# Re-timing the DRAM round trips in the retention and gMLP evacuation generators, and moving the initial-state split

A Trainium2 kernel in Tile, reviewed for correctness before it was run.

## The reference

~~~python
import math
import jax, jax.numpy as jnp
from jax import lax
import numpy as np
D_MODEL = 2048
BATCH = 1
SEQ = 256
DEPTH = 2
DEC_BATCH = 1
DEC_SEQ = 32
PAST_LEN = 128
CHUNK = 64
H_R = 8
DK = D_MODEL // 16
DV = D_MODEL // 8
QKW = H_R * DK
RV = H_R * DV
D_MLP = D_MODEL
G_MLP = 8
DG = D_MLP // G_MLP
GMLP_CHUNK = 128
ROPE_BASE = 10000.0
EPS = 1e-6
IN_SIZES = (QKW, QKW, RV, RV, D_MLP, D_MLP, D_MLP, D_MODEL, D_MODEL)
N_IN = QKW * 2 + RV * 2 + D_MLP * 3 + D_MODEL * 2
kernel_name = "retention_gmlp_gated_stream_step"
def _split_points():
    pts, acc = [], 0
    for s in IN_SIZES[:-1]:
        acc += s
        pts.append(acc)
    return pts
def rmsnorm(x, g):
    xf = x.astype(jnp.float32)
    y = xf * lax.rsqrt(jnp.mean(xf * xf, axis=-1, keepdims=True) + EPS)
    return (y * g.astype(jnp.float32)).astype(x.dtype)
def layernorm(x, g, b):
    xf = x.astype(jnp.float32)
    mu = jnp.mean(xf, axis=-1, keepdims=True)
    var = jnp.mean(jnp.square(xf - mu), axis=-1, keepdims=True)
    y = (xf - mu) * lax.rsqrt(var + EPS)
    return (y * g.astype(jnp.float32) + b.astype(jnp.float32)).astype(x.dtype)
def head_groupnorm(o):
    of = o.astype(jnp.float32)
    mu = jnp.mean(of, axis=-1, keepdims=True)
    var = jnp.mean(jnp.square(of - mu), axis=-1, keepdims=True)
    return ((of - mu) * lax.rsqrt(var + EPS)).astype(o.dtype)
def rotary(x, pos):
    half = DK // 2
    inv_freq = 1.0 / (ROPE_BASE ** (jnp.arange(half, dtype=jnp.float32) / half))
    ang = pos.astype(jnp.float32)[:, None] * inv_freq[None, :]
    cos = jnp.cos(ang)[None, :, None, :].astype(x.dtype)
    sin = jnp.sin(ang)[None, :, None, :].astype(x.dtype)
    x1, x2 = x[..., :half], x[..., half:]
    return jnp.concatenate([x1 * cos - x2 * sin, x1 * sin + x2 * cos], axis=-1)
def retention(q, k, v, s0, L):
    B, S, H, _ = q.shape
    nc = S // L
    dt = q.dtype
    log_gamma = jnp.log(1.0 - 2.0 ** (-5.0 - jnp.arange(H, dtype=jnp.float32)))
    idx = jnp.arange(L, dtype=jnp.float32)
    dist = jnp.abs(idx[:, None] - idx[None, :])
    intra_decay = jnp.exp(log_gamma[:, None, None] * dist[None]).astype(dt)
    q_dec = jnp.exp(log_gamma[None, :] * (idx[:, None] + 1.0))[..., None].astype(dt)
    k_dec = jnp.exp(log_gamma[None, :] * (L - 1.0 - idx[:, None]))[..., None].astype(dt)
    chunk_dec = jnp.exp(log_gamma * L)[None, :, None, None]
    def to_chunks(t):
        return jnp.moveaxis(t.reshape(B, nc, L, H, t.shape[-1]), 1, 0)
    qc, kc, vc = to_chunks(q), to_chunks(k), to_chunks(v)
    def step(state, inp):
        qi, ki, vi = inp
        scores = jnp.einsum('bihd,bjhd->bhij', qi, ki) * intra_decay[None]
        intra = jnp.einsum('bhij,bjhe->bihe', scores, vi)
        cross = jnp.einsum('bihd,bhde->bihe', qi * q_dec, state)
        new_state = (chunk_dec.astype(state.dtype) * state
                     + jnp.einsum('bjhd,bjhe->bhde', ki * k_dec, vi)).astype(state.dtype)
        return new_state, intra + cross
    s_fin, out = lax.scan(step, s0, (qc, kc, vc))
    out = jnp.moveaxis(out, 0, 1).reshape(B, S, H, v.shape[-1])
    return out, s_fin
def spatial_gate(u, vn, ws, ws_b):
    B, S, _ = u.shape
    L = GMLP_CHUNK if S >= GMLP_CHUNK else S
    ncg = S // L
    i = jnp.arange(L)
    mask = (i[:, None] // CHUNK) >= (i[None, :] // CHUNK)
    w = jnp.where(mask[None], ws[:, :L, :L], 0.0).astype(vn.dtype)
    vr = vn.reshape(B, ncg, L, G_MLP, DG)
    bias = jnp.transpose(ws_b[:, :L])[None, None, :, :, None].astype(vn.dtype)
    s = jnp.einsum('gij,bcjgd->bcigd', w, vr) + bias
    return u * s.reshape(B, S, D_MLP)
def mixer_layer(x, s0, pos, ret_chunk, norm_g, w_in, ws, ws_b, ln_g, ln_b,
                w_ret_out, w_mlp_out, w_o):
    B, S, _ = x.shape
    h = rmsnorm(x, norm_g)
    z = h @ w_in
    q, k, v, gr, u, vm, gm, ar, am = jnp.split(z, _split_points(), axis=-1)
    q = rotary(q.reshape(B, S, H_R, DK), pos)
    k = rotary(k.reshape(B, S, H_R, DK), pos) * (DK ** -0.5)
    v = v.reshape(B, S, H_R, DV)
    o, s_new = retention(q, k, v, s0, ret_chunk)
    o = head_groupnorm(o).reshape(B, S, RV)
    r_branch = (jax.nn.silu(gr) * o) @ w_ret_out
    u = jax.nn.gelu(u, approximate=False)
    vn = layernorm(jax.nn.gelu(vm, approximate=False), ln_g, ln_b)
    m = spatial_gate(u, vn, ws, ws_b)
    m_branch = (jax.nn.silu(gm) * m) @ w_mlp_out
    merged = jax.nn.sigmoid(ar) * r_branch + jax.nn.sigmoid(am) * m_branch
    return x + merged @ w_o, s_new, vn
def setup_inputs(seed: int = 0) -> dict:
    key = jax.random.key(seed)
    ks = jax.random.split(key, 14)
    f32 = jnp.float32
    nrm = lambda k, shape, scale: jax.random.normal(k, shape, f32) * scale
    return {
        "x_prompt": nrm(ks[0], (BATCH, SEQ, D_MODEL), 1.0),
        "x_sample": nrm(ks[1], (DEC_BATCH, DEC_SEQ, D_MODEL), 1.0),
        "state_ret": nrm(ks[2], (DEPTH, DEC_BATCH, H_R, DK, DV), 0.5),
        "norm_g": 1.0 + nrm(ks[3], (DEPTH, D_MODEL), 0.02),
        "w_in": nrm(ks[4], (DEPTH, D_MODEL, N_IN), D_MODEL ** -0.5),
        "ws": nrm(ks[5], (DEPTH, G_MLP, GMLP_CHUNK, GMLP_CHUNK), GMLP_CHUNK ** -0.5),
        "ws_b": 1.0 + nrm(ks[6], (DEPTH, G_MLP, GMLP_CHUNK), 0.1),
        "ln_g": 1.0 + nrm(ks[7], (DEPTH, D_MLP), 0.02),
        "ln_b": nrm(ks[8], (DEPTH, D_MLP), 0.01),
        "w_ret_out": nrm(ks[9], (DEPTH, RV, D_MODEL), RV ** -0.5),
        "w_mlp_out": nrm(ks[10], (DEPTH, D_MLP, D_MODEL), D_MLP ** -0.5),
        "w_o": nrm(ks[11], (DEPTH, D_MODEL, D_MODEL), D_MODEL ** -0.5),
        "final_g": 1.0 + nrm(ks[12], (D_MODEL,), 0.02),
    }
def reference(x_prompt, x_sample, state_ret, norm_g, w_in, ws, ws_b, ln_g, ln_b,
              w_ret_out, w_mlp_out, w_o, final_g):
    b_p, s_p = x_prompt.shape[0], x_prompt.shape[1]
    s_s = x_sample.shape[1]
    pos_p = jnp.arange(s_p)
    pos_s = PAST_LEN + jnp.arange(s_s)
    hp, hs = x_prompt, x_sample
    st_p, st_s, v_s = [], [], []
    for l in range(DEPTH):
        w_l = (norm_g[l], w_in[l], ws[l], ws_b[l], ln_g[l], ln_b[l],
               w_ret_out[l], w_mlp_out[l], w_o[l])
        s0 = jnp.zeros((b_p, H_R, DK, DV), hp.dtype)
        hp, sp, _ = mixer_layer(hp, s0, pos_p, CHUNK, *w_l)
        hs, ss, vs = mixer_layer(hs, state_ret[l], pos_s, s_s, *w_l)
        st_p.append(sp)
        st_s.append(ss)
        v_s.append(vs)
    y_prompt = rmsnorm(hp, final_g)
    y_sample = rmsnorm(hs, final_g)
    new_state_ret_prompt = jnp.stack(st_p)
    new_state_ret_sample = jnp.stack(st_s)
    new_gmlp_v_sample = jnp.stack(v_s)
    return (y_prompt, y_sample, new_state_ret_prompt, new_state_ret_sample, new_gmlp_v_sample)
_drawn_inputs = setup_inputs
def setup_inputs(seed=0):
    import zlib
    import numpy as np
    out = dict(_drawn_inputs(seed))
    spreads = {}
    factors = {'ln_g': 7.794, 'ln_b': 15.597, 'final_g': 8.454}
    for name, (base, spread) in spreads.items():
        noise = np.random.default_rng([zlib.crc32(name.encode()), seed]).standard_normal(out[name].shape)
        drawn = base * np.exp(spread * noise) if base else spread * noise
        out[name] = __import__('jax').numpy.asarray(drawn.astype(out[name].dtype))
    for name, factor in factors.items():
        out[name] = (out[name] * factor).astype(out[name].dtype)
    return out
~~~

## The kernel before

This version passed the check below.

~~~python
from contextlib import ExitStack
import numpy as np
import concourse.bass as bass
import concourse.tile as tile
from concourse import mybir
from concourse._compat import with_exitstack
F32 = mybir.dt.float32
F32R = mybir.dt.float32r
I32 = mybir.dt.int32
AF = mybir.ActivationFunctionType
ALU = mybir.AluOpType
P = 128
DM = 2048
DEPTH = 2
TP = 256
TS = 32
T = TP + TS
PAST = 128
NK = DM // P
NPR = DM // 256
H = 8
DK = 128
EPS = 1e-6
BLK = (0, 128, 160)
TOK = ((0, 128), (1, 128), (2, 32))
Q0, K0, V0, GR0, U0, VM0, GM0, AR0, AM0 = 0, 4, 8, 16, 24, 32, 40, 48, 56
W_RET, W_MLP, W_O = 64, 72, 80
NPAIRS = 88
KP = 4
NPC = NK // KP
LOOK = 3
WARM = 10
RAW = 4
@with_exitstack
def trunk(ctx: ExitStack, tc: tile.TileContext, a, o):
    nc = tc.nc
    V, S, PE = nc.vector, nc.scalar, nc.tensor
    sb = ctx.enter_context(tc.tile_pool(name="sb", bufs=1))
    psw = ctx.enter_context(tc.tile_pool(name="psw", bufs=2, space=bass.MemoryType.PSUM))
    psx = ctx.enter_context(tc.tile_pool(name="psx", bufs=4, space=bass.MemoryType.PSUM))
    dr = ctx.enter_context(tc.tile_pool(name="dr", bufs=1, space=bass.MemoryType.DRAM))
    ctx.enter_context(tc.manual_schedule())
    def st(shape, tag, dt=F32, bufs=1):
        return sb.tile(shape, dt, tag=tag, name=tag, bufs=bufs)
    def aux():
        return psx.tile([P, 512], F32, tag="aux", name="aux")
    xs = dr.tile([P, NK, T], F32, name="xs", tag="xs")
    ident = st([P, P], "ident")
    ones = st([P, 4], "ones")
    cos = st([P, T], "cos")
    sin = st([P, T], "sin")
    kdec = st([P, H, 3], "kdec")
    qdec = st([P, H, TS], "qdec")
    ng = st([P, DEPTH, NK], "ng")
    fg = st([P, NK], "fg")
    zero = st([P, P], "wsr", bufs=2)
    qdh = [st([P, P], f"qdh{i}", F32R) for i in range(2)]
    qdl = [st([P, P], f"qdl{i}", F32R) for i in range(2)]
    w2s = [st([P, P], f"w2s{i}", F32R) for i in range(2)]
    mvl = st([P, 3, 2], "mvl")
    rst = st([P, 3], "rstok")
    def load(dst, src):
        nc.sync.dma_start(out=dst, in_=src)
    def rsqrt(src, n, tag):
        v = st([P, n], tag + "v", bufs=2)
        V.tensor_scalar(out=v, in0=src, scalar1=EPS, scalar2=None, op0=ALU.add)
        return newton(v, n, tag)
    def newton(v, n, tag, wide=None):
        y = st([P, n], tag + "y", bufs=2)
        t = st([P, n], tag + "t", bufs=2)
        V.tensor_scalar(out=t.bitcast(I32), in0=v.bitcast(I32), scalar1=1, scalar2=None,
                        op0=ALU.logical_shift_right)
        V.tensor_scalar(out=y.bitcast(I32), in0=t.bitcast(I32), scalar1=-1, scalar2=0x5F3759DF,
                        op0=ALU.mult, op1=ALU.add)
        for i in range(3):
            V.scalar_tensor_tensor(out=t, in0=y, scalar=-0.5, in1=y, op0=ALU.mult, op1=ALU.mult)
            V.tensor_tensor(out=t, in0=t, in1=v, op=ALU.mult)
            if i == 2 and wide is not None:
                shape = [P, n, wide.shape[2]]
                V.scalar_tensor_tensor(out=wide, in0=t.unsqueeze(2).to_broadcast(shape), scalar=1.5,
                                       in1=y.unsqueeze(2).to_broadcast(shape), op0=ALU.add, op1=ALU.mult)
                return wide
            V.scalar_tensor_tensor(out=y, in0=t, scalar=1.5, in1=y, op0=ALU.add, op1=ALU.mult)
        return y
    def to_hi(src, hi):
        S.copy(out=hi, in_=src)
    def to_lo(src, hi, lo):
        V.tensor_tensor(out=lo, in0=src, in1=hi.bitcast(F32), op=ALU.subtract)
    def mm3(out, lh, ll, rh, rl, start=True, stop=True):
        PE.matmul(out, lh, rh, start=start, stop=False)
        PE.matmul(out, lh, rl, start=False, stop=False)
        PE.matmul(out, ll, rh, start=False, stop=stop)
    HALF = slice(64, 128)
    ODD = (slice(32, 64), slice(96, 128))
    def fourfold(x):
        z4 = st([P, 2, P], "z4")
        S.copy(out=z4.rearrange("p j (r t) -> p j r t", r=4),
               in_=x[:, :, TP:T].unsqueeze(2).to_broadcast([P, 2, 4, TS]))
        return z4
    class Set:
        def __init__(self, phys):
            self.phys = phys
            self.hi, self.lo = [None] * NPR, [None] * NPR
        def alloc(self, c):
            self.hi[c] = st([P, 2, T], f"{self.phys}h{c}", F32R)
            self.lo[c] = st([P, 2, T], f"{self.phys}l{c}", F32R)
            return self.hi[c], self.lo[c]
    state = {}
    def prep_hi(hs, c, x, g):
        hi, lo = hs.alloc(c)
        for jj in range(2):
            kt = 2 * c + jj
            S.activation(out=hi[:, jj], in_=x[:, jj], func=AF.Copy, scale=g[:, kt:kt + 1])
    def prep_lo(hs, c, x, g):
        hi, lo = hs.hi[c], hs.lo[c]
        for jj in range(2):
            kt = 2 * c + jj
            V.scalar_tensor_tensor(out=lo[:, jj], in0=x[:, jj], scalar=g[:, kt:kt + 1],
                                   in1=hi[:, jj].bitcast(F32), op0=ALU.mult, op1=ALU.subtract)
    def add_sq(c, x):
        if c == 0:
            state["acc2"] = st([P, 2, T], "acc2")
            S.activation(out=state["acc2"], in_=x, func=AF.Square)
            yield
        else:
            sq = st([P, 2, T], "z", bufs=3)
            S.activation(out=sq, in_=x, func=AF.Square)
            yield
            V.tensor_tensor(out=state["acc2"], in0=state["acc2"], in1=sq, op=ALU.add)
    def rs_gen(last=None):
        acc = state["acc2"][:, 0]
        parts = [acc]
        if last is None:
            V.tensor_tensor(out=acc, in0=acc, in1=state["acc2"][:, 1], op=ALU.add)
            x4 = st([P, P], "wsr", bufs=2)
            V.tensor_copy(out=x4.rearrange("p (r t) -> p r t", r=4),
                          in_=acc[:, TP:T].unsqueeze(1).to_broadcast([P, 4, TS]))
            yield
            yield
        else:
            parts.append(last)
        p = aux()
        PE.matmul(p[:, 0:3], ident, ones[:, 1:4], start=True, stop=False)
        for n, x in enumerate(parts):
            for b in range(3):
                t = x4 if b == 2 and last is None else x[:, BLK[b]:BLK[b] + P]
                PE.matmul(p[:, b:b + 1], t, ones[:, 0:1],
                          start=False, stop=(n == len(parts) - 1 and b == 2))
        v = st([P, 3], "rsv")
        V.tensor_scalar(out=v, in0=p[:, 0:3], scalar1=1.0 / DM, scalar2=EPS, op0=ALU.mult, op1=ALU.add)
        yb = newton(v, 3, "rs", st([P, 3, P], "z", bufs=3))
        yield
        yield
        p = aux()
        PE.matmul(p[:, 0:128], yb[:, 0], ident, start=True, stop=True)
        PE.matmul(p[:, 128:256], yb[:, 1], ident, start=True, stop=True)
        PE.matmul(p[:, 256:288], yb[:, 2], ident[:, 96:128], start=True, stop=True)
        if last is not None:
            state["rs"] = p[:, 0:T]
        else:
            rs = st([P, T], "rsb")
            S.copy(out=rs, in_=p[:, 0:T])
            S.copy(out=rst, in_=yb[:, :, 0])
            yield
            state["rs"] = rs
            cr, sr = st([P, T], "cosr"), st([P, T], "sinr")
            V.tensor_tensor(out=cr, in0=cos, in1=rs, op=ALU.mult)
            V.tensor_tensor(out=sr, in0=sin, in1=rs, op=ALU.mult)
            state["cr"], state["sr"] = cr, sr
    def bc2(x):
        return x.unsqueeze(1).to_broadcast([P, 2, T])
    def scaled(ps, tag="z", bufs=3):
        z = st([P, 2, T], tag, bufs=bufs)
        V.tensor_tensor(out=z, in0=ps[:, :, 0:T], in1=bc2(state["rs"]), op=ALU.mult)
        return z
    def put_tokens(zt, src):
        V.transpose(out=zt[:, :, 0:8], in_=src[:, :, 0:TP].rearrange("p j (b t) -> p j b t", t=TS))
        V.transpose(out=zt[:, :, 8:12], in_=src[:, :, TP:T].unsqueeze(2).to_broadcast([P, 2, 4, TS]))
    def write_blocks(zt):
        zd = dr.tile([24, 32, 4, 32], F32, name="zd", tag="zd", bufs=3)
        for q in range(4):
            load(zd[:, :, q].rearrange("x t c -> t x c"), zt[32 * q:32 * q + 32])
        return zd
    def read_blocks(zd, dst):
        load(dst, zd.rearrange("(y b) t a c -> (b t) y (a c)", b=4))
    def write_tokens(zt):
        return write_blocks(zt.rearrange("p j b c -> p (j b) c"))
    def read_tokens(zd, dst):
        read_blocks(zd, dst.rearrange("p j b c -> p (j b) c"))
    def halves2(p):
        return p.rearrange("p (j c) -> p j c", j=2)
    def evac_vm(l, c, ps):
        if state.get("vml") != l:
            state["vml"] = l
            state["bst"] = st([P, 3, NPR, 6], "bst")
        bst = state["bst"]
        zt = st([P, 2, 12, TS], "zt")
        put_tokens(zt, ps)
        zd = write_tokens(zt)
        yield
        yield
        if c == 0:
            state["vmt"] = st([P, NPR, 2, 3, P], "vmacc")
        vmt = state["vmt"]
        read_tokens(zd, vmt[:, c])
        yield
        yield
        while "rs" not in state:
            yield
        for b in range(3):
            S.activation(out=vmt[:, c, :, b], in_=vmt[:, c, :, b], func=AF.Gelu, scale=rst[:, b:b + 1])
        yield
        for b in range(3):
            V.bn_stats(out=bst[:, b, c], in_=vmt[:, c, :, b])
        if c == NPR - 1:
            for b in range(3):
                V.bn_aggr(out=mvl[:, b], in_=bst[:, b].rearrange("p a s -> p (a s)"))
            state["ln"] = rsqrt(mvl[:, :, 1], 3, "ln")
    def load_sgu(l, g):
        if g == NPR:
            return
        lg, lb = st([P, 416], "c0", bufs=2)[:, 0:256], st([P, 256], "c1", bufs=2)
        load(lg, a["ln_g"][l, g].partition_broadcast(P))
        load(lb, a["ln_b"][l, g].partition_broadcast(P))
        bs = st([P, 384], "wh", bufs=2)[:, 0:T]
        load(bs, a["ws_b"][l, g].partition_broadcast(P))
        wr = st([P, P], "wsr", bufs=2)
        load(wr, a["ws"][l, g])
        wq = st([P, TS], "wsq", bufs=2)
        load(wq, a["ws_s"][l, g])
        state["sgu", g] = (lg, lb, bs, wr, wq)
    def sgu_gen(l, g):
        if g == 0:
            load_sgu(l, 0)
        lg, lb, bs, wr, wq = state.pop(("sgu", g))
        while "ln" not in state:
            yield
        if g == 0:
            yield
        vmt, r = state["vmt"], state["ln"]
        if g == NPR - 1:
            state.pop("ln")
        V.memset(wr[64:128, 0:64], 0.0)
        w2 = st([P, 2, P], "wsp", F32R)
        to_hi(wr, w2[:, 0])
        wsk = st([P, TS], "wsk", F32R, bufs=2)
        to_hi(wq, wsk)
        for b in range(3):
            x = vmt[:, g, :, b]
            V.scalar_tensor_tensor(out=x, in0=x, scalar=mvl[:, b, 0:1], in1=halves2(lg),
                                   op0=ALU.subtract, op1=ALU.mult)
            V.scalar_tensor_tensor(out=x, in0=x, scalar=r[:, b:b + 1], in1=halves2(lb),
                                   op0=ALU.mult, op1=ALU.add)
            if b == 0:
                yield
                to_lo(wr, w2[:, 0], w2[:, 1])
                for q in ODD:
                    to_lo(wq[q], wsk[q], wsk[q])
        yield
        vh, vl = st([P, 2, 3, P], "vh", F32R, bufs=2), st([P, 2, 2, P], "vl", F32R, bufs=2)
        to_hi(vmt[:, g], vh)
        load(halves2(o["gv"][l, :, g * 256:g * 256 + 256]), vmt[0:TS, g, :, 2])
        load_sgu(l, g + 1)
        yield
        to_lo(vmt[:, g, :, 0:2], vh[:, :, 0:2], vl)
        to_lo(vmt[HALF, g, :, 2], vh[HALF, :, 2], vh[HALF, :, 2])
        yield
        while ("u", g) not in state:
            yield
        sg = st([P, 2, T], "rqh")
        ps_ = aux()
        for d in range(2):
            p = aux().rearrange("p (b h i) -> p b h i", b=2, h=2)
            for b in range(2):
                PE.matmul(p[:, b], vh[:, d, b], w2, start=True, stop=False)
                PE.matmul(p[:, b, 0], vl[:, d, b], w2[:, 0], start=False, stop=True)
            PE.matmul(ps_[:, d * TS:d * TS + TS], vh[:, d, 2], wsk, start=True, stop=True)
            x = sg[:, d, 0:TP].rearrange("p (b i) -> p b i", b=2)
            V.tensor_tensor(out=x, in0=p[:, :, 1], in1=bs[:, 0:TP].rearrange("p (b i) -> p b i", b=2), op=ALU.add)
            V.tensor_tensor(out=x, in0=p[:, :, 0], in1=x, op=ALU.add)
        V.tensor_tensor(out=sg[:, :, TP:T], in0=ps_[:, 0:2 * TS].rearrange("p (d i) -> p d i", d=2),
                        in1=bs[:, TP:T].unsqueeze(1).to_broadcast([P, 2, TS]), op=ALU.add)
        V.tensor_tensor(out=sg, in0=sg, in1=state.pop(("u", g)), op=ALU.mult)
        state["s", g] = sg
    def evac_u(l, g, ps):
        z = scaled(ps, "zu", 2)
        S.activation(out=z, in_=z, func=AF.Gelu)
        yield
        state["u", g] = z
    def evac_gm(l, g, ps):
        z = scaled(ps)
        S.activation(out=z, in_=z, func=AF.Silu)
        yield
        while ("s", g) not in state:
            yield
        V.tensor_tensor(out=z, in0=z, in1=state.pop(("s", g)), op=ALU.mult)
        hi, lo = state["mg"].alloc(g)
        to_hi(z, hi)
        yield
        to_lo(z, hi, lo)
    def evac_am(l, c, ps):
        z = scaled(ps)
        S.activation(out=z, in_=z, func=AF.Sigmoid)
        state["sig", c] = z
        return
        yield
    SIG = (("rqh", 1), ("rql", 1), ("rkh", 1), ("rkl", 1), ("zu", 2), ("zu", 2), ("z", 3), ("z", 3))
    def evac_ar(l, c, ps):
        z = scaled(ps, *SIG[c])
        S.activation(out=z, in_=z, func=AF.Sigmoid)
        state["sig", c] = z
        return
        yield
    def evac_mlp(l, c, ps):
        if c == 0:
            t = st([P, 8 * 768], "vmacc")
            n = NPR * 2 * T
            state["acc"] = t[:, 0:n].rearrange("p (c j t) -> p c j t", c=NPR, j=2)
            state["rows"] = t[:, n:n + 1536].rearrange("p (n j b c) -> p n j b c", n=2, j=2, b=3)
        V.tensor_tensor(out=state["acc"][:, c], in0=ps[:, :, 0:T], in1=state.pop(("sig", c)), op=ALU.mult)
        return
        yield
    def rotary(ps, tag, key):
        cr, sr = state["cr"], state["sr"]
        r = st([P, 2, T], "zu", bufs=2)
        t = st([P, 2, T], "z", bufs=3)
        V.tensor_tensor(out=r, in0=ps[:, :, 0:T], in1=bc2(cr), op=ALU.mult)
        bh = [64, 2, T]
        V.tensor_tensor(out=t[0:64], in0=ps[64:128, :, 0:T],
                        in1=sr[64:128].unsqueeze(1).to_broadcast(bh), op=ALU.mult)
        yield
        V.tensor_tensor(out=t[64:128], in0=ps[0:64, :, 0:T],
                        in1=sr[0:64].unsqueeze(1).to_broadcast(bh), op=ALU.mult)
        V.tensor_tensor(out=r, in0=r, in1=t, op=ALU.add)
        hi, lo = st([P, 2, T], tag + "h", F32R), st([P, 2, T], tag + "l", F32R)
        to_hi(r, hi)
        yield
        to_lo(r, hi, lo)
        state[key] = r, hi, lo
    def pre_q(l, hp):
        for h in (2 * hp, 2 * hp + 1):
            d = st([P, 416], "c0", bufs=2)
            load(d, a["dmask"][h])
            state["d", h] = d
            s0 = st([P, 256], "c1", bufs=2)
            load(s0, a["s0"][l, h])
            state["s0", h] = s0
    def evac_q(l, hp, ps):
        yield from rotary(ps, "rq", "q")
    def evac_k(l, hp, ps):
        yield from rotary(ps, "rk", "k")
        r, rh, rl = state["k"]
        q, qh, ql = state["q"]
        r4 = fourfold(r)
        zt = st([P, 2, 12, TS], "zt")
        put_tokens(zt, r)
        zd = write_tokens(zt)
        yield
        kf = state["rows"][:, 0]
        for jj in range(2):
            h = 2 * hp + jj
            p, p2 = aux(), aux()
            j0, j1 = slice(0, 128), slice(128, 256)
            mm3(p[:, 0:256], rh[:, jj, j0], rl[:, jj, j0], qh[:, jj, 0:256], ql[:, jj, 0:256])
            mm3(p[:, 256:384], rh[:, jj, j1], rl[:, jj, j1], qh[:, jj, j1], ql[:, jj, j1])
            PE.matmul(p2[:, 0:TS], r4[:, jj], q[:, jj, TP:T], start=True, stop=True)
            d = state.pop(("d", h))
            w = st([P, 2 * T], "z", bufs=3)
            V.tensor_tensor(out=w[:, 0:384], in0=p[:, 0:384], in1=d[:, 0:384], op=ALU.mult)
            V.tensor_tensor(out=w[:, 384:416], in0=p2[:, 0:TS], in1=d[:, 384:416], op=ALU.mult)
            V.tensor_tensor(out=w[:, 416:448], in0=q[:, jj, TP:T], in1=qdec[:, h], op=ALU.mult)
            wh, wl = st([P, 384], "wh", F32R, bufs=2), st([P, 384], "wl", F32R, bufs=2)
            w2 = w2s[jj][:, 0:TS]
            parts = ((w[:, 0:384], wh, wl), (w[:, 416:448], qdh[jj][:, 0:TS], qdl[jj][:, 0:TS]),
                     (w[HALF, 384:416], w2[HALF], w2[HALF]))
            for src, hi, lo in parts[:2]:
                to_hi(src, hi)
            to_hi(w[:, 384:416], w2)
            yield
            for src, hi, lo in parts:
                to_lo(src, hi, lo)
            state["w", h] = (wh, wl)
            if jj == 0:
                read_tokens(zd, kf)
        yield
        kh, kl = st([P, 2, 3, P], "kdh", F32R), st([P, 2, 2, P], "kdl", F32R)
        for jj in range(2):
            for b in range(3):
                dc = kdec[:, 2 * hp + jj, b:b + 1]
                S.activation(out=kh[:, jj, b], in_=kf[:, jj, b], func=AF.Copy, scale=dc)
        for jj in range(2):
            for b in range(3):
                q = HALF if b == 2 else slice(0, P)
                V.scalar_tensor_tensor(out=kl[:, jj, b] if b < 2 else kh[q, jj, b], in0=kf[q, jj, b],
                                       scalar=kdec[q, 2 * hp + jj, b:b + 1],
                                       in1=kh[q, jj, b].bitcast(F32), op0=ALU.mult, op1=ALU.subtract)
        state["kd"] = (kh, kl)
    def evac_v(l, h, ps):
        jj = h % 2
        zt = st([P, 2, 12, TS], "zt")
        put_tokens(zt, ps)
        s0 = state.pop(("s0", h))
        s0h, s0l = st([P, 256], "s0h", F32R), st([P, 256], "s0l", F32R)
        to_hi(s0, s0h)
        zd = write_tokens(zt)
        yield
        to_lo(s0, s0h, s0l)
        yield
        vf = state["rows"][:, 1 - jj]
        read_tokens(zd, vf)
        yield
        yield
        vh, vl = st([P, 2, 3, P], "vh", F32R, bufs=2), st([P, 2, 2, P], "vl", F32R, bufs=2)
        for b in range(3):
            S.activation(out=vh[:, :, b], in_=vf[:, :, b], func=AF.Copy, scale=rst[:, b:b + 1])
        yield
        for b in range(2):
            V.scalar_tensor_tensor(out=vl[:, :, b], in0=vf[:, :, b], scalar=rst[:, b:b + 1],
                                   in1=vh[:, :, b].bitcast(F32), op0=ALU.mult, op1=ALU.subtract)
        for q in ODD:
            V.scalar_tensor_tensor(out=vh[q, :, 2], in0=vf[q, :, 2], scalar=rst[q, 2:3],
                                   in1=vh[q, :, 2].bitcast(F32), op0=ALU.mult, op1=ALU.subtract)
        yield
        while ("w", h) not in state or "kd" not in state:
            yield
        wh, wl = state.pop(("w", h))
        kh, kl = state["kd"]
        if jj:
            state.pop("kd")
        po, pq = aux(), aux()
        v0, v1, u0, u1 = vh[:, :, 0], vh[:, :, 1], vl[:, :, 0], vl[:, :, 1]
        pa, pb, pc = halves2(po[:, 0:256]), halves2(po[:, 256:512]), pq[:, 0:256]
        mm3(pa, wh[:, 0:128], wl[:, 0:128], v0, u0)
        mm3(pb, wh[:, 128:256], wl[:, 128:256], v0, u0, stop=False)
        mm3(pb, wh[:, 256:384], wl[:, 256:384], v1, u1, start=False)
        PE.matmul(halves2(pc), w2s[jj], vh[:, :, 2], start=True, stop=False)
        mm3(pc, qdh[jj], qdl[jj], s0h, s0l, start=False)
        bst = st([P, 3, 6], "gst", bufs=2)
        mv = st([P, 3, 2], "mvg", bufs=2)
        src = (po[:, 0:256], po[:, 256:512], pq[:, 0:256])
        for b in range(3):
            V.bn_stats(out=bst[:, b], in_=src[b])
        for b in range(3):
            V.bn_aggr(out=mv[:, b], in_=bst[:, b])
        y = rsqrt(mv[:, :, 1], 3, "gn")
        nb = st([P, 3], "gnb", bufs=2)
        V.scalar_tensor_tensor(out=nb, in0=mv[:, :, 0], scalar=-1.0, in1=y, op0=ALU.mult, op1=ALU.mult)
        yield
        on = st([P, 3, 256], "on")
        for b in range(3):
            S.activation(out=on[:, b], in_=src[b], func=AF.Identity, bias=nb[:, b:b + 1], scale=y[:, b:b + 1])
        p = aux()
        mm3(halves2(p[:, 0:256]), kh[:, jj, 0], kl[:, jj, 0], v0, u0, stop=False)
        mm3(halves2(p[:, 0:256]), kh[:, jj, 1], kl[:, jj, 1], v1, u1, start=False)
        PE.matmul(halves2(p[:, 256:512]), kh[:, jj, 2], vh[:, :, 2], start=True, stop=True)
        so = st([P, 2, 256], "so")
        S.copy(out=so[:, 0], in_=p[:, 0:256])
        V.scalar_tensor_tensor(out=so[:, 1], in0=s0, scalar=float(GAMMA[h] ** TS), in1=p[:, 256:512],
                               op0=ALU.mult, op1=ALU.add)
        yield
        load(o["sp"][l, h], so[:, 0])
        load(o["ss"][l, h], so[:, 1])
        zt = st([P, 24, TS], "zt")
        V.transpose(out=zt, in_=on.rearrange("p b (f t) -> p (b f) t", t=TS))
        zd = write_blocks(zt)
        yield
        yield
        zr = state["rows"][:, 1 - jj].rearrange("p j b c -> p (j b) c")
        read_blocks(zd, zr)
        yield
        yield
        state["on", h] = zr.rearrange("p (b j) t -> p j b t", b=3)
    def evac_gr(l, h, ps):
        z = scaled(ps)
        S.activation(out=z, in_=z, func=AF.Silu)
        yield
        while ("on", h) not in state:
            yield
        on = state.pop(("on", h))
        x = z[:, :, 0:TP].rearrange("p j (b t) -> p j b t", b=2)
        V.tensor_tensor(out=x, in0=x, in1=on[:, :, 0:2], op=ALU.mult)
        V.tensor_tensor(out=z[:, :, TP:T], in0=z[:, :, TP:T], in1=on[:, :, 2, 0:TS], op=ALU.mult)
        hi, lo = state["rg"].alloc(h)
        to_hi(z, hi)
        yield
        to_lo(z, hi, lo)
    def evac_ret(l, c, ps):
        z = state.pop(("sig", c))
        V.tensor_tensor(out=z, in0=ps[:, :, 0:T], in1=z, op=ALU.mult)
        V.tensor_tensor(out=z, in0=z, in1=state["acc"][:, c], op=ALU.add)
        hi, lo = state["mr"].alloc(c)
        to_hi(z, hi)
        yield
        to_lo(z, hi, lo)
    def load_x(l, c):
        if c < NPR:
            x = st([P, 2, T], "zu", bufs=2)
            load(x, (a["x"] if l == 0 else xs)[:, 2 * c:2 * c + 2])
            state["x", c] = x
    def pre_o(l, c):
        if c == 0:
            load_x(l, 0)
            load_x(l, 1)
    def evac_o(l, c, ps):
        x = state.pop(("x", c))
        V.tensor_tensor(out=x, in0=ps[:, :, 0:T], in1=x, op=ALU.add)
        if l + 1 < DEPTH:
            hs = state["h"]
            prep_hi(hs, c, x, ng[:, l + 1])
            sq = add_sq(c, x)
            next(sq)
            yield
            prep_lo(hs, c, x, ng[:, l + 1])
            run(sq)
            load(xs[:, 2 * c:2 * c + 2], x)
            if c == NPR - 1:
                state.pop("rs")
                start(rs_gen())
        else:
            if c == 0:
                state["yg"] = st([P, NPR, 2, T], "vmacc")
            scale_out(c, x, 0)
            scale_out(c, x, 1)
            sq = add_sq(c, x)
            next(sq)
            yield
            run(sq)
        load_x(l, c + 2)
    def run(gen):
        for _ in gen:
            pass
    def scale_out(c, x, jj):
        kt = 2 * c + jj
        S.activation(out=state["yg"][:, c, jj], in_=x[:, jj], func=AF.Copy, scale=fg[:, kt:kt + 1])
    def evac_last(jj, c, p):
        x, acc2 = state["x", c], state["acc2"]
        V.tensor_tensor(out=x[:, jj], in0=p, in1=x[:, jj], op=ALU.add)
        sq = st([P, 2, T], "z", bufs=3)[:, 0]
        V.tensor_tensor(out=sq, in0=x[:, jj], in1=x[:, jj], op=ALU.mult)
        if jj == 0:
            V.tensor_tensor(out=acc2[:, 0], in0=acc2[:, 0], in1=acc2[:, 1], op=ALU.add)
            V.tensor_tensor(out=acc2[:, 0], in0=acc2[:, 0], in1=sq, op=ALU.add)
        scale_out(c, x, jj)
        return sq
    jobs = []
    sets = {}
    for l in range(DEPTH):
        A, B = ("A", "B") if l % 2 == 0 else ("B", "A")
        hs, mg, rg, mr = Set(A), Set(B), Set(B), Set(A)
        sets[l] = (hs, mg, rg, mr)
        def job(pair, ops, fn, c, pre=None, l=l):
            jobs.append((l, pair, ops, fn, c, pre))
        for c in range(NPR):
            job(VM0 + c, hs, evac_vm, c)
        for g in range(NPR):
            job(U0 + g, hs, evac_u, g, lambda l, g: start(sgu_gen(l, g)))
            job(GM0 + g, hs, evac_gm, g)
        job(AM0, hs, evac_am, 0)
        for c in range(NPR):
            if c + 1 < NPR:
                job(AM0 + c + 1, hs, evac_am, c + 1)
            job(W_MLP + c, mg, evac_mlp, c)
        for hp in range(H // 2):
            job(Q0 + hp, hs, evac_q, hp, pre_q)
            job(K0 + hp, hs, evac_k, hp)
            for jj in range(2):
                job(V0 + 2 * hp + jj, hs, evac_v, 2 * hp + jj)
            for jj in range(2):
                job(GR0 + 2 * hp + jj, hs, evac_gr, 2 * hp + jj)
        for c in range(NPR):
            job(AR0 + c, hs, evac_ar, c)
        for c in range(NPR):
            job(W_RET + c, rg, evac_ret, c)
        for c in range(NPR):
            job(W_O + c, mr, evac_o, c, pre_o)
    pieces = [(j, i) for j in range(2, len(jobs)) for i in range(NPC)]
    pieces = [(0, 0), (1, 0), (0, 1), (0, 2), (1, 1), (0, 3), (1, 2), (1, 3)] + pieces
    raws, halves = {}, {}
    def emit_raw(s):
        if s >= len(pieces):
            return
        j, i = pieces[s]
        l, pair = jobs[j][0], jobs[j][1]
        r = st([P, KP, 256], "raw", bufs=RAW)
        n = KP if s else KP // 2
        for k in range(0, KP, n):
            yield
            load(r[:, k:k + n], wsrc(l, pair)[:, i * KP + k:i * KP + k + n])
        raws[s] = r
    def wsrc(l, pair):
        if pair < 64:
            return a["w_in"][l, pair]
        return a[("w_ret", "w_mlp", "w_o")[(pair - 64) // 8]][l, (pair - 64) % 8]
    def emit_hi(s):
        if s >= len(pieces):
            return
        h = st([P, KP, 256], "whi", F32R, bufs=LOOK + 2)
        to_hi(raws[s], h)
        halves[s] = (h, None)
    def emit_lo(s):
        if s >= len(pieces):
            return
        r, h = raws.pop(s), halves[s][0]
        lo = st([P, KP, 256], "wlo", F32R, bufs=LOOK + 1)
        to_lo(r, h, lo)
        halves[s] = (h, lo)
    active = []
    def start(gen):
        active.append(gen)
    def tick():
        for g in list(active):
            try:
                next(g)
            except StopIteration:
                active.remove(g)
    x0 = st([P, NPR, 2, T], "vmacc")
    hs0 = sets[0][0]
    def load0(c):
        load(x0[:, c], a["x"][:, 2 * c:2 * c + 2])
    def prep0(c):
        prep_hi(hs0, c, x0[:, c], ng[:, 0])
        prep_lo(hs0, c, x0[:, c], ng[:, 0])
    V.memset(zero, 0.0)
    V.memset(ones, 0.0)
    V.memset(ones[:, 0:1], 1.0)
    V.memset(mvl, 1.0)
    S.copy(out=fg[:, 0:1], in_=ones[:, 0:1])
    warm = aux()
    for _ in range(WARM):
        PE.matmul(warm[:, 0:P], zero, zero, start=True, stop=True)
    load(ng, a["norm_g"])
    load0(0)
    first = emit_raw(0)
    next(first)
    next(first)
    load0(1)
    run(first)
    run(emit_raw(1))
    load0(2)
    load0(3)
    run(emit_raw(2))
    load0(4)
    load0(5)
    run(emit_raw(3))
    for q in qdh + qdl:
        S.copy(out=q, in_=zero)
    for q in w2s:
        S.copy(out=q, in_=zero)
    prep0(0)
    h0 = st([P, KP, 256], "whi", F32R, bufs=LOOK + 2)
    l0 = st([P, KP, 256], "wlo", F32R, bufs=LOOK + 1)
    r0 = raws.pop(0)
    for k in range(0, KP, KP // 2):
        ks = slice(k, k + KP // 2)
        if k:
            prep0(1)
        to_hi(r0[:, ks], h0[:, ks])
        to_lo(r0[:, ks], h0[:, ks], l0[:, ks])
    halves[0] = h0, l0
    emit_hi(1)
    emit_lo(1)
    prep0(2)
    prep0(3)
    emit_hi(2)
    emit_lo(2)
    prep0(4)
    prep0(5)
    run(emit_raw(4))
    load0(6)
    load0(7)
    run(emit_raw(5))
    for n, t in (("ident", ident), ("cos", cos), ("sin", sin), ("kdec", kdec), ("qdec", qdec),
                 ("final_g", fg)):
        load(t, a[n])
    emit_hi(3)
    run(emit_raw(6))
    tiles = {}
    last = len(jobs) - 1
    for s, (j, i) in enumerate(pieces):
        l, pair, ops, fn, c, pre = jobs[j]
        emit_hi(s + LOOK + 1)
        emit_lo(s + LOOK)
        run(emit_raw(s + LOOK + RAW))
        if s == 1:
            prep0(6)
            prep0(7)
        if i == 0:
            if j == last:
                tiles[j] = [aux(), aux()]
            else:
                ps = psw.tile([P, 2, 512], F32, tag="ps", name="ps")
                tiles[j] = [ps[:, 0], ps[:, 1], ps]
            hs, mg, rg, mr = sets[l]
            state["mg"], state["rg"], state["mr"] = mg, rg, mr
            if l + 1 < DEPTH:
                state["h"] = sets[l + 1][0]
            if pre is not None:
                pre(l, c)
        po = tiles[j]
        h, lo = halves.pop(s)
        def mm(k, jj):
            kt = i * KP + k
            xh, xl = ops.hi[kt // 2][:, kt % 2], ops.lo[kt // 2][:, kt % 2]
            cs = slice(jj * 128, jj * 128 + 128)
            mm3(po[jj][:, 0:T], h[:, k, cs], lo[:, k, cs], xh, xl,
                start=(kt == 0), stop=(kt == NK - 1))
        if j == last and i == NPC - 1:
            for jj in range(2):
                for k in range(KP):
                    mm(k, jj)
                last_sq = evac_last(jj, c, po[jj][:, 0:T])
        else:
            for k in range(KP):
                for jj in range(2):
                    mm(k, jj)
            if i == NPC - 1:
                start(fn(l, c, po[2]))
        tick()
        if 1 <= s < 5:
            for cc in (2 * s - 2, 2 * s - 1):
                start(add_sq(cc, x0[:, cc]))
        if s == 5:
            start(rs_gen())
    while active:
        tick()
    run(rs_gen(last_sq))
    yg, rs = state["yg"], state["rs"]
    for jj in range(2):
        V.tensor_tensor(out=yg[:, 0, jj], in0=rs, in1=yg[:, 0, jj], op=ALU.mult)
        load(o["y"][:, jj], yg[:, 0, jj])
    for c in range(1, NPR):
        V.tensor_tensor(out=yg[:, c], in0=bc2(rs), in1=yg[:, c], op=ALU.mult)
        load(o["y"][:, 2 * c:2 * c + 2], yg[:, c])
GAMMA = [1.0 - 2.0 ** (-5.0 - h) for h in range(H)]
def _consts():
    f = np.float32
    half = DK // 2
    inv = f(1) / np.power(f(10000), np.arange(half, dtype=f) / f(half))
    pos = np.concatenate([np.arange(TP), PAST + np.arange(TS)]).astype(f)
    ang = (inv[:, None] * pos[None, :]).astype(np.float64)
    c, s = np.cos(ang).astype(f), np.sin(ang).astype(f)
    g = np.array(GAMMA, dtype=np.float64)
    i = np.arange(TP)
    sc = DK ** -0.5
    jb, ib = np.arange(P)[:, None], i[None, :]
    causal = (ib // 64) >= (jb // 64)
    d = np.where(causal[None], g[:, None, None] ** np.abs(ib - jb)[None], 0.0) * sc
    kd = np.zeros((P, H, 3))
    p = np.arange(P)[:, None]
    for b in range(2):
        kd[:, :, b] = g[None, :] ** (TP - 1 - (p + b * P)) * sc
    kd[:, :, 2] = g[None, :] ** (TS - 1 - p % TS) * sc
    d = np.concatenate([d, d[:, :, :P], np.tile(d[:, :TS, :TS], (1, P // TS, 1))], -1)
    qd = g[None, :, None] ** (np.arange(TS)[None, None, :] + 1.0)
    return {
        "cos": np.concatenate([c, c], 0),
        "sin": np.concatenate([s, -s], 0),
        "dmask": d.astype(f),
        "kdec": kd.astype(f),
        "qdec": np.ascontiguousarray(np.broadcast_to(qd, (P, H, TS))).astype(f),
        "ident": np.eye(P, dtype=f),
    }
def kernel(**inputs):
    import concourse.bacc as _bacc
    from concourse.bass_utils import run_bass_kernel_spmd as _run
    x = {k: np.asarray(v) for k, v in inputs.items()}
    cc = np.ascontiguousarray
    def pmajor(v):
        return cc(np.moveaxis(v.reshape(v.shape[:-1] + (NK, P)), -1, 0))
    def wlay(w):
        n = w.shape[-1] // 256
        return cc(w.reshape(DEPTH, NK, P, n, 256).transpose(0, 3, 2, 1, 4))
    xt = np.concatenate([x["x_prompt"][0], x["x_sample"][0]], 0).T.reshape(NK, P, T)
    wsb = x["ws_b"]
    arrays = {
        "x": cc(xt.transpose(1, 0, 2)),
        "w_in": wlay(x["w_in"]),
        "w_ret": wlay(x["w_ret_out"]),
        "w_mlp": wlay(x["w_mlp_out"]),
        "w_o": wlay(x["w_o"]),
        "norm_g": pmajor(x["norm_g"]),
        "final_g": pmajor(x["final_g"]),
        "ws": cc(x["ws"].transpose(0, 1, 3, 2)),
        "ws_s": cc(np.tile(x["ws"].transpose(0, 1, 3, 2)[:, :, :TS, :TS], (1, 1, P // TS, 1))),
        "ws_b": cc(np.concatenate([wsb, wsb, wsb[:, :, :TS]], -1)),
        "ln_g": cc(x["ln_g"].reshape(DEPTH, NPR, 256)),
        "ln_b": cc(x["ln_b"].reshape(DEPTH, NPR, 256)),
        "s0": cc(x["state_ret"][:, 0]),
    }
    arrays.update(_consts())
    outs = {
        "y": (P, NK, T),
        "sp": (DEPTH, H, DK, 256),
        "ss": (DEPTH, H, DK, 256),
        "gv": (DEPTH, TS, DM),
    }
    nc = _bacc.Bacc("TRN2", target_bir_lowering=False, num_devices=1, dynamic_dma_scratch_size=1024)
    a, o = {}, {}
    for n, v in arrays.items():
        a[n] = nc.dram_tensor(f"in_{n}", v.shape, mybir.dt.from_np(v.dtype), kind="ExternalInput").ap()
    for n, shape in outs.items():
        o[n] = nc.dram_tensor(f"out_{n}", shape, F32, kind="ExternalOutput").ap()
    with tile.TileContext(nc) as tc:
        trunk(tc, a, o)
    r = _run(nc, [{f"in_{n}": v for n, v in arrays.items()}], core_ids=[0]).results[0]
    y = r["out_y"].transpose(2, 1, 0).reshape(T, DM)
    return (
        cc(y[None, :TP]),
        cc(y[None, TP:]),
        r["out_sp"][:, None],
        r["out_ss"][:, None],
        r["out_gv"][:, None],
    )
~~~

## The change

The change adds one more `yield` between issuing each transposed block's read-back from DRAM and the first Scalar or Vector instruction that consumes it. This keeps the in-order engines from sitting on the DMA's latency while weight splitting waits behind them. In `evac_v` the high/low split of the initial state `s0` moves from the start of the generator to just before its matmul. The single-slot tiles `s0h` and `s0l` are then held for fewer ticks, and the next head no longer asks for them while the previous head still needs them. The arithmetic is unchanged.

~~~diff
--- before.py
+++ after.py
@@ -204,8 +204,9 @@
         vmt = state["vmt"]
         read_tokens(zd, vmt[:, c])
         yield
         yield
+        yield
         while "rs" not in state:
             yield
         for b in range(3):
             S.activation(out=vmt[:, c, :, b], in_=vmt[:, c, :, b], func=AF.Gelu, scale=rst[:, b:b + 1])
@@ -382,8 +383,9 @@
             state["w", h] = (wh, wl)
             if jj == 0:
                 read_tokens(zd, kf)
         yield
+        yield
         kh, kl = st([P, 2, 3, P], "kdh", F32R), st([P, 2, 2, P], "kdl", F32R)
         for jj in range(2):
             for b in range(3):
                 dc = kdec[:, 2 * hp + jj, b:b + 1]
@@ -398,23 +400,24 @@
     def evac_v(l, h, ps):
         jj = h % 2
         zt = st([P, 2, 12, TS], "zt")
         put_tokens(zt, ps)
+        zd = write_tokens(zt)
+        yield
+        yield
+        vf = state["rows"][:, 1 - jj]
+        read_tokens(zd, vf)
+        yield
+        yield
+        yield
         s0 = state.pop(("s0", h))
         s0h, s0l = st([P, 256], "s0h", F32R), st([P, 256], "s0l", F32R)
-        to_hi(s0, s0h)
-        zd = write_tokens(zt)
-        yield
-        to_lo(s0, s0h, s0l)
-        yield
-        vf = state["rows"][:, 1 - jj]
-        read_tokens(zd, vf)
-        yield
-        yield
         vh, vl = st([P, 2, 3, P], "vh", F32R, bufs=2), st([P, 2, 2, P], "vl", F32R, bufs=2)
         for b in range(3):
             S.activation(out=vh[:, :, b], in_=vf[:, :, b], func=AF.Copy, scale=rst[:, b:b + 1])
-        yield
+        to_hi(s0, s0h)
+        yield
+        to_lo(s0, s0h, s0l)
         for b in range(2):
             V.scalar_tensor_tensor(out=vl[:, :, b], in0=vf[:, :, b], scalar=rst[:, b:b + 1],
                                    in1=vh[:, :, b].bitcast(F32), op0=ALU.mult, op1=ALU.subtract)
         for q in ODD:
@@ -466,8 +469,9 @@
         yield
         yield
         zr = state["rows"][:, 1 - jj].rearrange("p j b c -> p (j b) c")
         read_blocks(zd, zr)
+        yield
         yield
         yield
         state["on", h] = zr.rearrange("p (b j) t -> p j b t", b=3)
     def evac_gr(l, h, ps):
~~~

## The check

The check is the build for the chip, then a run in the instruction-level simulator with its race detector on. The run must end, and the outputs must be finite and agree with the reference within bounds. The ways it can end:

A. it passes
B. a data race: two accesses to the same memory (SBUF, PSUM or DRAM) that nothing orders, a PSUM bank conflict among them
C. a semaphore race: a wait that different increments can meet, or an increment or clear that is not ordered with a wait and can change what the wait sees
D. deadlock or hang: instructions wait on each other for ever, whether the build finds the cycle, the simulator stops, or the run times out
E. NaN or inf turns up in an output or on the way
F. wrong values: finite, but they differ from the reference by more than the check allows
G. a read of memory that was never written or still holds another tile's data, or an access out of bounds
H. the build refuses the kernel: no space, an operand or instruction that the hardware rules do not allow, or a check of the builder such as low-precision accumulation
I. the chip stops the program with an error

## The review, before the run

No operand, shape, dtype or formula changes. What changes is program order. The risks are a generator that finds a `state` key missing, a view of `rows` overwritten too early, and a single-slot tile requested before its predecessor's last reader.

**Retention, ticks counted from the first Q piece.** A generator's first segment runs in the tick of its job's last piece.
- `evac_k` starts at 7. It writes `zd` at 9, issues `read_tokens(zd, kf)` at 11, and now builds `kh`/`kl` and sets `state["kd"]` at 14 (was 13).
- `evac_v` for the even head starts at 11. It reads back at 13, does `vh` and `to_hi(s0, s0h)` at 16, the low parts at 17, output matmuls at 18, state matmuls at 19, `write_blocks` at 20, `read_blocks` at 22, and sets `state["on", h]` at 25.
- The odd head runs four ticks later: 15, 17, 20, 21, 22, 23, 24, 26, 29.

**`rows[:, 0]`.** `kf` is written at 11 and last read at 14. The odd head's `vf` is written at 17 and last read at 21. `zr` is written at 26 and read by `evac_gr` at 29. The next pair's `kf` comes at 35. Each write follows the previous read in program order, so Tile orders them.

**`rows[:, 1]`.** `vf` is live 13 to 17 and `zr` 22 to 25; the next write is at 37. Safe.

**`s0`, `s0h`, `s0l`.** `s0` is popped at 16 and 20, after `pre_q` at 0. Its last read, the `so[:, 1]` update, is at 19 and 23. The next `pre_q` reuses the two `c1` slots at 24, after tick 23. `s0h`/`s0l` live 16 to 18 and 20 to 22, so the one slot no longer overlaps; formerly the odd head wrote it at 15 while the even head read it at 17.

**Other tags.** `kdh` lives 14 to 23 and returns at 38. `kd` is popped at 22 and set again at 38. `wh`/`wl` and the persistent `qdh`, `qdl`, `w2s` are rewritten at 34 or later. `z` holds the gate tiles 19–26 and 23–30, with the next rotary temporary at 27, at most two of three slots. `zt` and `zd` keep their order. `aux` peaks at three of four. `rg.alloc` for the last head is at 29 and W_RET starts at 56.

**gMLP, least trusted place.** Let s0 be VM7's last piece. `state["ln"]` now appears at s0+6, so `sgu_gen(0)` starts its main part at s0+7 and calls `load_sgu(l, 1)` at s0+9. `sgu_gen(1)` starts at s0+9 and immediately does `state.pop(("sgu", g))`. `active` keeps start order and generator 0 stands first, so the key exists; there is no margin left.

Generator 1 also writes `wsp` (one slot) at s0+9, while generator 0's matmuls read the old one at s0+11. The earlier version already had this overlap, at s0+9 against s0+10. ScalarE waits for PE there, so a cycle must be ruled out:
- PE needs weights for pieces s0+10 and s0+11. Their high parts were emitted at s0+6 and s0+7, their low parts at s0+7 and s0+8.
- Generator 0's `vh` is on ScalarE before the blocked copy.
- Its `vl` is on VectorE at s0+10, ahead of generator 1's `to_lo(wr, ...)`. `emit_lo` for s0+13 needs a high part emitted at the start of s0+9, also ahead.
- Three `aux` tiles fit in four slots.
- VectorE's memset of the new `wr` waits for a just-issued load. That load waits only for work that stands ahead of the blocked copy.

PE therefore advances and frees `wsp`: a stall, not a deadlock. `load_sgu(l, 2)` at s0+11 follows generator 0's last read of `bs` in the same tick.

**`evac_vm`.** The `rs` wait still holds in both layers (l=0: set at 11, first GELU at 12). All `bn_stats` precede `bn_aggr`.

**Numerics, uninitialised reads, space.** Same operations on the same data; no tile grows.

A 94%, B 1%, C 0.5%, D 2.5%, E 0.3%, F 0.7%, G 0.5%, H 0.4%, I 0.1%.

Forecast: A

## The result

The version passed the check.

## An earlier try

An earlier version of this change deadlocked:

~~~text
DeadlockException: Deadlock detected!
Tile s0h_6357 (needed by I-6359, InstTensorCopy from kernel.py::86) is waiting for a slot of tag 's0h' (without tag= or offset=, a tile's tag is its name) of pool 'sb' (bufs=1); all of that tag's slots are held by s0h_6206.
Tile raw_6406 (needed by I-6407, InstDMACopy from kernel.py::63) is waiting for a slot of tag 'raw' (without tag= or offset=, a tile's tag is its name) of pool 'sb' (bufs=4); all of that tag's slots are held by raw_6253, raw_6284, raw_6328, raw_6369.
If the tiles on a line above must be live at the same time, raise bufs= for their tag or give some of them another tag.
  line 807, in kernel: with tile.TileContext(nc) as tc:
~~~

From that version to this one:

~~~diff
--- before.py
+++ after.py
@@ -401,22 +401,22 @@
         jj = h % 2
         zt = st([P, 2, 12, TS], "zt")
         put_tokens(zt, ps)
+        zd = write_tokens(zt)
+        yield
+        yield
+        vf = state["rows"][:, 1 - jj]
+        read_tokens(zd, vf)
+        yield
+        yield
+        yield
         s0 = state.pop(("s0", h))
         s0h, s0l = st([P, 256], "s0h", F32R), st([P, 256], "s0l", F32R)
-        to_hi(s0, s0h)
-        zd = write_tokens(zt)
-        yield
-        to_lo(s0, s0h, s0l)
-        yield
-        vf = state["rows"][:, 1 - jj]
-        read_tokens(zd, vf)
-        yield
-        yield
-        yield
         vh, vl = st([P, 2, 3, P], "vh", F32R, bufs=2), st([P, 2, 2, P], "vl", F32R, bufs=2)
         for b in range(3):
             S.activation(out=vh[:, :, b], in_=vf[:, :, b], func=AF.Copy, scale=rst[:, b:b + 1])
-        yield
+        to_hi(s0, s0h)
+        yield
+        to_lo(s0, s0h, s0l)
         for b in range(2):
             V.scalar_tensor_tensor(out=vl[:, :, b], in0=vf[:, :, b], scalar=rst[:, b:b + 1],
                                    in1=vh[:, :, b].bitcast(F32), op0=ALU.mult, op1=ALU.subtract)
~~~

## Which parts matter

Each of these was run through the same check:

- the change without its part at lines 208 to 208 (from `while "rs" not in state:`) of the kernel before: passed the check
- the change without its part at lines 386 to 386 (from `kh, kl = st([P, 2, 3, P], "kdh", F32R), st([P, 2, 2, P], "kdl", F32R)`) of the kernel before: passed the check

## Why

The riskiest place is the single-slot tile `s0h`, and the earlier try shows why. Ticks below count from the first Q piece of a head pair. The even `evac_v` starts at tick 11 and the odd one at 15. `tick()` steps the generators in start order, so within one tick the even head's code comes first.

**The kernel before.** The even head wrote `s0h` at 11, wrote `vh` at 15 and read both in its matmuls at 17. The odd head's `to_hi(s0, s0h)` came at 15, after the even head's `vh` in the same tick. ScalarE waited on that copy for the slot. Everything TensorE needed from ScalarE was already ahead of the copy, so TensorE reached `mm3(pc, qdh[jj], qdl[jj], s0h, s0l, start=False)` and freed the slot.

**The earlier try.** The added `yield` moved the even head's `vh` to 16 and its matmuls to 18, while the odd head's `to_hi(s0, s0h)` stayed at 15.
- The holder is the even head's `s0h`, first written at 11. The waiter is the odd head's copy at 15.
- The even head's `vh` activations at 16 stand behind that waiting copy on ScalarE.
- TensorE's matmuls at 18 need `vh`, and they are the last readers of the held `s0h`.
- So the copy waits for the matmuls, the matmuls wait for `vh`, and `vh` stands behind the copy.

The tile numbers fit this count. Each step calls `emit_raw(s + LOOK + RAW)`. With ScalarE stuck at tick 15, `emit_hi` for piece 20 never runs. The raws of pieces 20 to 23, requested at steps 13 to 16, then hold all four slots. `raw_6253`, `raw_6284` and `raw_6328` precede `s0h_6357`, `raw_6369` follows it, and `raw_6406` of step 17 waits. The second line of the report is therefore a consequence of the first.

**This version.** `to_hi(s0, s0h)` now follows the `vh` loop in the same segment. The even head holds `s0h` from 16 to 18 and the odd head from 20 to 22. The odd head requests the slot only after the even head's last reader in program order. `to_lo(s0, s0h, s0l)` moved with it, to 17 and 21. VectorE therefore no longer meets the odd head's `to_lo` ahead of the even head's `vl`, as it would have in the earlier try (16 against 17).

**`s0` itself.** It stays live until `so[:, 1]` at 19 and 23. `pre_q` of the next pair takes the two `c1` slots at 24.

**`state["rows"]`.** The extra ticks lengthen each use, but every write still follows the last read of the previous use. Half 0 holds `kf` 11–14, `vf` 17–21 and `zr` 26–29. Half 1 holds `vf` 13–17 and `zr` 22–25.

**gMLP.** Count from VM7's last piece. Generator 0 now calls `load_sgu(l, g + 1)` at tick 9, the tick in which generator 1 first runs `state.pop(("sgu", g))`. Start order saves it. One more `yield` in `evac_vm` would put the load at 10 and raise a missing key while tracing (not run).

Generator 1 also requests the single `wsp` slot at 9, while generator 0 reads the old tile at 11. Generator 0's `to_hi(vmt[:, g], vh)` is ahead of that request on ScalarE, and its `to_lo` into `vl` at 10 is ahead of generator 1's `to_lo` of `wr` on VectorE, so this is a stall.

The runs without the added `yield` in `evac_vm`, and without the one in `evac_k`, both passed. Neither tick is needed for correctness.

The evidence does not settle whether the extra ticks save time, whether `bufs=2` on `s0h` and `s0l` would also have cured the earlier try, or what happens without the added `yield` before `state["on", h]`. The report does not say which head pair stopped first.

## On a chip

The pass does not show that three ticks cover a block's read-back from DRAM on a chip, or that the two ticks before it cover the write; the DMA page of the Trainium skill puts a roughly fixed cost of about 2 µs on each transfer, besides the time for its bytes, and each block makes a write and then a read. If the ticks are too short, the engines wait longer and results do not change, because that ordering is a dependency and not a count of ticks; this last point rests on the kernel's use of Tile, and no chip run is shown.

## The review in hindsight

The forecast was right. The deciding step was the lifetime count: "`s0h`/`s0l` live 16 to 18 and 20 to 22, so the one slot no longer overlaps". The earlier try confirms that this slot was the dangerous one.

The review also named the zero margin at `state.pop(("sgu", g))`, and it cleared `wsp` by asking what stands ahead of the blocked ScalarE copy.

One gap remains. For `s0h` it noted the old overlap, "formerly the odd head wrote it at 15 while the even head read it at 17", but did not apply that same test to it. Doing so would have shown that the old overlap depended on the even head's `vh` coming first in tick 15. It would also have shown that the added tick closes a cycle if the split stays where it was and the tag keeps one slot. The verdict did not need this.

## What to carry to other kernels

When a delay is added inside one of several interleaved generators, list every tile, single-slot ones first, that a later generator requests while earlier ones still hold all the slots of its tag. Where the engines issue in code order, as under `tc.manual_schedule()` here, check for each that everything the holder's last reader needs from the waiting engine stands before the waiting instruction in code order, and do the same for each engine that would stall behind it; one tick can turn a harmless stall into a cycle. Placing the first write of such a tile nearer its use, after the other operands that the same engine produces, shortened the hold and removed the cycle here. In a deadlock report with several waiting tiles, count which line follows from the other before choosing a tag to change.
